# A change to a kernel

A Trainium2 kernel in Tile. Each change is traced through the code before it is run; then its result is given, and at the end why.

## The inputs

From the reference program:

~~~python
D_MODEL = 1024
BATCH = 1
SEQ = 256
DEPTH = 1
GRID_W = 64
CTX_LEN = 256
N_MOD = 6
EPS = 1e-6
MLA_HEADS = 4
MLA_Q_RANK = 256
MLA_KV_RANK = 128
MLA_NOPE = 128
MLA_ROPE = 64
MLA_V = 128
MLA_QK = MLA_NOPE + MLA_ROPE
ROPE_AXIS = MLA_ROPE // 2
ROPE_BASE = 10000.0
Q_BLOCK = 128
ML_HEADS = 4
ML_QK = 64
ML_V = 128
ML_CHUNK = 64
CONV_W = 3
FGATE_BIAS_LO = 3.0
FGATE_BIAS_HI = 6.0
MLA_COLS = MLA_Q_RANK + MLA_KV_RANK + MLA_ROPE
ML_COLS = 2 * ML_HEADS * ML_QK + 2 * ML_HEADS * ML_V + 4 * ML_HEADS
IN_COLS = MLA_COLS + ML_COLS
MIX_WIDTH = MLA_HEADS * MLA_V + ML_HEADS * ML_V
PEER_HEADS = 8
N_KEYS = 128
N_EXPERTS = N_KEYS * N_KEYS
PEER_DK = 256
PEER_DKH = PEER_DK // 2
PEER_TOPK = 16
PEER_BLOCK = 128
DEPTH_2 = 2
HEAD_DIM = 64
N_ATTN_HEADS = 8
ATTN_WIDTH = N_ATTN_HEADS * HEAD_DIM
DILATED_PATTERNS = ((128, 1), (512, 4), (2048, 16))
ROPE_THETA = 10000.0
NEG_INF = -1e30
N_DELTA_HEADS = 4
DELTA_DK = 128
DELTA_DV = 128
DELTA_K_WIDTH = N_DELTA_HEADS * DELTA_DK
def setup_inputs(seed=0):
    out = dict(first_inputs(seed))
    for name, value in second_inputs(seed + 1).items():
        if name != "x":
            out[name + "_2"] = value
    return out
def setup_inputs(seed=0):
    import zlib
    import numpy as np
    out = dict(_drawn_inputs(seed))
    spreads = {}
    factors = {'g_norm1': 8.0,
     'g_cq': 8.0,
     'g_ckv': 8.0,
     'g_qn': 8.0,
     'g_kn': 8.0,
     'b_igate': 64.0,
     'g_mlstm': 51.064,
     'g_norm2': 22.992,
     'ffn_conv_b_2': 26.751,
     'dn_norm_w_2': 8.0,
     'norm_pre_mix_2': 4.618,
     'norm_post_mix_2': 7.254,
     'norm_pre_ffn_2': 5.313,
     'norm_post_ffn_2': 7.549}
    for name, (base, spread) in spreads.items():
        noise = np.random.default_rng([zlib.crc32(name.encode()), seed]).standard_normal(out[name].shape)
        drawn = base * np.exp(spread * noise) if base else spread * noise
        out[name] = __import__('jax').numpy.asarray(drawn.astype(out[name].dtype))
    for name, factor in factors.items():
        out[name] = (out[name] * factor).astype(out[name].dtype)
    return out
~~~

## The kernel

This version passes the check below. Parts that the changes do not touch are left out, as marked.

~~~python
from contextlib import ExitStack
import ml_dtypes
import numpy as np
import concourse.bass as bass
import concourse.tile as tile
from concourse import mybir
F32 = mybir.dt.float32
F32R = mybir.dt.float32r
BF = mybir.dt.bfloat16
F16 = mybir.dt.float16
U32 = mybir.dt.uint32
AF = mybir.ActivationFunctionType
OP = mybir.AluOpType
AX = mybir.AxisListType
PSUM = bass.MemoryType.PSUM
P = 128
D = 1024
T = 256
KD = D // P
EPS = 1e-6
NEG = -1e30
MLA_H, NOPE, ROPE, QK = 4, 128, 64, 192
ML_H = 4
CH = 32
NB = T // CH
PH, NKEY, TOPK = 8, 128, 16
NJ1 = 36
LAG = 3
WS = 16384.0
PLO = 1000
GR = 82
PD = 1
GD = 0
VP = 3
NE = 1
POOLQ = 3, 7, 11, 15
POOLU = 2, 4, 6, 9, 11, 13, 16, 18, 20, 23, 25, 27, 30, 32, 34
LOS = 4
XY = 2
WARM = 15
WARM2 = 12
DLAG = 4
TAILF = 5
TAILV = 5
NRAW = 6
NWIDE = 40
AVF = 4, 6, 8, 10
TLF = 11, 12, 13, 14, 15, 16
AHEAD = 16
AH, HD = 8, 64
DH = 4
FF = 2816
NFF = FF // P
# ... lines 54 to 99 left out
    rows, cols = tt // 64, tt % 64
# ... lines 101 to 137 left out
def _fm2(w, cols):
    return np.concatenate([_fm(w, cols[:P]).reshape(P, -1), _fm(w, cols[P:]).reshape(P, -1)], 1)
def _fm(w, cols):
    w = np.asarray(w)[:, cols]
    return np.ascontiguousarray(w.reshape(-1, P, w.shape[1]).transpose(1, 0, 2))
def _col(v):
    return np.asarray(v).reshape(-1, P).T
# ... lines 145 to 151 left out
    wa = g["w_ada"][0]
# ... lines 153 to 171 left out
    eu = g["expert_u"][0].reshape(P, 64, 2, KD, P)
# ... lines 173 to 176 left out
    def add(name, m):
        VEC[name] = (sum(x.shape[1] for x in cols), m.shape[1])
        cols.append(m)
# ... lines 180 to 205 left out
        def add2(name, m):
            VEC2[name] = (sum(x.shape[1] for x in cols), m.shape[1])
            cols.append(m)
# ... lines 209 to 219 left out
class Split:
    def __init__(self, hi, lo):
        self.hi, self.lo = hi, lo
    def __getitem__(self, i):
        return Split(self.hi[i], self.lo[i])
    def r(self, pat, **k):
        return Split(self.hi.rearrange(pat, **k), self.lo.rearrange(pat, **k))
class Kern:
    def __init__(self, nc, tc, I, out, dbg=None):
        self.nc, self.tc, self.I, self.out = nc, tc, I, out
        self.dbg = dbg or {}
        self.mods = {}
        self.spool = None
        self.wide = None
    def bank(self, shape=(P, 512)):
        return self.ps.tile([P, 512], F32, tag="b", name="b")
    def mm3(self, out, L, R, start, stop):
        mm = self.nc.tensor.matmul
        mm(out, L.hi, R.hi, start=start, stop=False, skip_group_check=True)
        mm(out, L.hi, R.lo, start=False, stop=False, skip_group_check=True)
        self.lastmm = mm(out, L.lo, R.hi, start=False, stop=stop, skip_group_check=True)
    def mm(self, out, l, r, start=True, stop=True):
        self.nc.tensor.matmul(out, l, r, start=start, stop=stop, skip_group_check=True)
    def split(self, src, shape, hi="act", lo="dve"):
        d = self.SS(shape)
        self.split_into(d, src, hi, lo)
        return d
    def split_into(self, dst, src, hi="act", lo="dve"):
        nc = self.nc
        if hi == "act":
            nc.scalar.activation(dst.hi, src, AF.Copy)
        else:
            nc.vector.tensor_copy(dst.hi, src)
        e = nc.vector if lo == "dve" else nc.gpsimd
        e.tensor_tensor(dst.lo, src, dst.hi.bitcast(F32), op=OP.subtract)
    def v(self, name, i=0, n=1):
        o, m = VEC[name]
        return self.vec[:, o + i:o + i + n]
    def raw(self, src, i=0, k=1, n=1024):
        raw = self.wpool.tile([P, 1040], F32, tag="raw", name="raw", bufs=NRAW)[:, :n]
        self.nc.sync.dma_start(raw, src[:, i * n:(i + 1) * n])
        return raw if k == 1 else raw.rearrange("p (k c) -> p k c", k=k)
    def wtile(self, n):
        pool, bufs = self.spool or (self.wpool, 2)
        h = pool.tile([P, 1024], F32R, tag="wh", name="wh", bufs=bufs)
        l = pool.tile([P, 1024], F32R, tag="wl", name="wl", bufs=bufs)
        return Split(h, l)[:, :n]
    def wsplit(self, src, n=1024, **kw):
        s = self.wtile(n)
        if len(src.shape) == 3:
            s = s.r("p (k c) -> p k c", k=src.shape[1])
        self.split_into(s, src, **kw)
        return s
    def wtail(self, src):
        out = []
        for hf in range(2):
            out.append(self.SS([P, 512], "wt"))
            self.split_into(out[hf], src[:, hf * 512:(hf + 1) * 512])
        return out
    def finish(self, acc, parts):
        for b in range(2):
            for hf in range(2):
                for n, (a, w) in enumerate(parts):
                    self.mm3(acc[2 * b + hf], a[:, b * P:(b + 1) * P], w[hf], False, n == len(parts) - 1)
    def upmm(self, w, hT, out):
        for k in range(KD):
            self.mm3(out, w[:, k], hT[k], k == 0, k == KD - 1)
        return out
    def stack(self, pieces):
        n = len(pieces) * P
        out = [self.SS([P, 2, n], "st") for _ in range(KD // 2)]
        for i, src in enumerate(pieces):
            for k2, d in enumerate(out):
                self.split_into(d[:, :, i * P:(i + 1) * P], src[:, 2 * k2:2 * k2 + 2])
        return out
    def stacked(self, ws, hT, b, toks):
        pts, n = [self.bank() for _ in ws], 2 * P
        self.rowmm([(pt[:, :n], [w[k // 2][:, k % 2] for k in range(KD)]) for w, pt in zip(ws, pts)], hT, b)
        yield
        for pt in pts:
            toks.append(self.S([P, n], name="tok"))
            self.nc.scalar.activation(toks[-1], pt[:, :n], AF.Copy)
        yield
    def rowmm(self, sums, hT, b):
        o = slice(b * P, (b + 1) * P)
        for out, w in sums:
            for k in range(KD):
                self.mm(out, hT[k].hi[:, o], w[k].hi, k == 0, False)
                self.mm(out, hT[k].hi[:, o], w[k].lo, False, False)
        for out, w in sums:
            for k in range(KD):
                self.mm(out, hT[k].lo[:, o], w[k].hi, False, k == KD - 1)
    def unstack(self, toks, out):
        for b, t in enumerate(toks):
            for i in range(2):
                self.nc.tensor.transpose(out[:, i * T + b * P:i * T + (b + 1) * P], t[:, i * P:(i + 1) * P], self.ident)
    def warm(self, n):
        pw = self.bank()
        for _ in range(n):
            self.mm(pw[:, :P], self.ident, self.ident)
    def row_sums(self, out, i, n, t):
        self.mm(out[:n, :t.shape[1]], self.pick[:, 7 - i:7 - i + n], t, start=(i == 0), stop=(i == n - 1))
    def row_cols(self, out, rows):
        n, m = rows.shape
        r = self.S([n, m], name="rc")
        self.nc.scalar.activation(r, rows, AF.Copy)
        self.cols_of(out, r)
    def cols_of(self, out, r):
        n, m = r.shape
        for b in range(m // P):
            self.mm(out[:, b * n:(b + 1) * n], r[:, b * P:(b + 1) * P], self.ident[:n, :n])
    def rsqrt(self, a):
# ... lines 332 to 341 left out
        self.last = v.scalar_tensor_tensor(r, u, 5.266789859856189, q, op0=OP.add, op1=OP.mult)
        return r
    def rsqrt_cols(self, src, n, scale):
        a = self.S([P, n], name="rqa")
        self.nc.vector.tensor_scalar(a, src, scale, EPS, op0=OP.mult, op1=OP.add)
        return self.rsqrt(a)
    def bcast_row(self, out, col, start=True):
        self.mm(out, col.to_broadcast([P, P]), self.ident, start=start)
    def dump(self, name, ap):
        if name in self.dbg:
            if isinstance(ap, list):
                for i in range(4):
                    self.nc.sync.dma_start(self.dbg[name][:, i // 2, i % 2 * 512:(i % 2 + 1) * 512], ap[i])
            else:
                self.nc.sync.dma_start(self.dbg[name], ap)
    def S(self, shape, dt=F32, name="t"):
        n = (2 if dt in (BF, F16) else 4) * int(np.prod(shape[1:]))
        if self.wide is not None and 1024 < n <= 2080:
            return self.wide.tile(list(shape), dt, tag="w", name=name, bufs=NWIDE)
        c = min(c for c in self.classes if n <= c)
        return self.pool.tile(list(shape), dt, tag=f"c{c}", name=name, bufs=self.classes[c])
    def pair(self):
        t = self.R((P, 2, T), F32R)
        return Split(t[:, 0], t[:, 1])
    def SS(self, shape, name="s"):
        return Split(self.S(shape, F32R, name + "h"), self.S(shape, F32R, name + "l"))
    def build(self):
        nc, tc, I = self.nc, self.tc, self.I
        with ExitStack() as es:
            cp = self.cp = es.enter_context(tc.tile_pool(name="cp", bufs=1))
            self.vec = cp.tile(list(I["vec"].shape), F32, name="vec")
            self.ident = cp.tile([P, P], F32, name="ident")
            self.eps = cp.tile([P, 1], F32, name="eps")
            self.ones = cp.tile([P, P], F32, name="ones")
            nc.vector.memset(self.eps, EPS)
            nc.vector.memset(self.ones, 1.0)
            self.half = cp.tile([P, 2], F32, name="half")
            nc.vector.memset(self.half, 0.0)
            self.pick = cp.tile([P, 15], F32, name="pick")
# ... lines 381 to 386 left out
            self.rp = es.enter_context(tc.tile_pool(name="rp", bufs=1, side="right", reuse_waits="tile"))
            self.xpool = ExitStack()
            self.x = self.xpool.enter_context(tc.tile_pool(name="xx", bufs=1, side="right")).tile([P, 2, D], F32, name="x")
            self.X = [self.x[:, b, h * 512:(h + 1) * 512] for b in range(2) for h in range(2)]
            self.ps = es.enter_context(tc.tile_pool(name="ps", bufs=8, space=PSUM, reuse_waits="tile"))
            self.wpool = es.enter_context(tc.tile_pool(name="wp", bufs=2, reuse_waits="tile"))
            acc = self.peer(*self.block1())
            self.block2(acc)
    def R(self, shape=(P, 512), dt=F32):
        return self.rp.tile(list(shape), dt, tag="r", name="r", bufs=8)
    def block1(self):
        nc, tc, I = self.nc, self.tc, self.I
        H = ExitStack()
        hpool = H.enter_context(tc.tile_pool(name="hp", bufs=1, side="right"))
        early = ExitStack()
        epool = early.enter_context(tc.tile_pool(name="ep", bufs=1))
# ... lines 403 to 405 left out
        cx = epool.tile([P, 2, D], F32, name="cx")
        src = [cx[:, 0], cx[:, 1], self.x[:, 0], self.x[:, 1]]
# ... lines 408 to 411 left out
        s2 = self.S([P, KD, 2], name="s2")
        nc.scalar.activation(s2, cc, AF.Silu)
        self.s2 = self.cp.tile([P, KD, 32], F32, name="s2p")
# ... lines 415 to 417 left out
        for i in range(4):
            junk = epool.tile([P, D], BF, tag="junk", name="junk", bufs=2)
# ... lines 420 to 424 left out
        mod = self.mods[0] = self.cp.tile([P, 16, 2], F32, name="mod0")
        a1 = self.S([P, KD, 2], name="a1")
        LAT = slice(T, 512)
        pkv, pkr, pcq = [self.bank() for _ in range(3)]
        bg = self.cp.tile([P, 16], F32, name="bg")
        hT, ws = [], []
# ... lines 431 to 446 left out
                nc.vector.tensor_tensor(half[:, m], pv[:, 0, m], self.v("b_ada", 8 * m + c).to_broadcast([P, 2]),
                                        op=OP.add)
                nc.vector.tensor_tensor(mod[:, 8 * m + c], pv[:, 1, m], half[:, m], op=OP.add)
            nc.vector.tensor_scalar(a1[:, c], mod[:, 8 + c], 1.0, self.v("g1", c), op0=OP.add, op1=OP.mult)
        def feature(c):
# ... lines 452 to 454 left out
            h = Split(self.R(dt=F32R), hpool.tile([P, 512], F32R, name=f"hTl{c}"))
            h32 = epool.tile([P, 512], F32, tag="h32", name="h32", bufs=3)
# ... lines 457 to 465 left out
        def latents(c):
            for w, o in ws[:2]:
                self.mm3(o, w[:, c], hT[c], c == 0, c == KD - 1)
        def weight(i, f, o):
            w = self.SS([P, 1024], "w1").r("p (k c) -> p k c", k=KD)
            self.split_into(w, self.raw(I["w1"][i], f, KD))
            ws.append((w, o))
# ... lines 473 to 490 left out
        self.pool = b1.enter_context(tc.tile_pool(name="b1", bufs=1, reuse_waits="tile"))
        self.classes = {128: 36, 512: 6, 1024: 18, 2048: 16, 4096: 8, 8192: 4}
        def proj(i, f, sl, out, w=None):
            if w is None:
                w = self.wsplit(self.raw(I["w1"][i], f, KD))
            for k in range(KD):
                self.mm3(out, w[:, k], hT[k][:, sl], k == 0, k == KD - 1)
        mix = self.SS([P, 8, T], "mix")
        ml = {}
        def lane_in():
# ... lines 501 to 531 left out
            def values():
                vS = ml["v"] = self.S([P, 4, 512], name="vS")
                pvs = [self.bank() for _ in range(4)]
                for hf in range(2):
                    for k2 in range(2):
                        w = self.wsplit(self.raw(I["w1"][4 + hf], k2, 2))
                        for i in range(4):
                            for k in range(2):
                                kk = hf * 4 + k2 * 2 + k
                                self.mm3(pvs[i], hT[kk][:, i * P:(i + 1) * P], w[:, k], kk == 0, kk == KD - 1)
                        yield
# ... lines 543 to 545 left out
            def forget():
                ml["dec"] = yield from self.decays(gate)
            yield from self.glanes(forget(), values())
            og = ml["og"] = self.S([P, ML_H, T], name="og")
            for hf in range(2):
                po = self.bank()
                for f in range(2):
                    proj(6 + hf, f, LAT, po[:, f * T:(f + 1) * T])
                    yield
                nc.scalar.activation(og[:, 2 * hf:2 * hf + 2], po.rearrange("p (f t) -> p f t", f=2), AF.Sigmoid)
            for h in range(ML_H):
                nc.vector.tensor_scalar(og[:, h], og[:, h], self.v("gml", h), None, op0=OP.mult)
            yield
        def lane():
            yield from lane_in()
            H.close()
            late = ExitStack()
            self.lp = late.enter_context(tc.tile_pool(name="lp", bufs=1, side="right", reuse_waits="tile"))
            yield from self.mlstm(ml, mix, half)
            late.close()
        def ada():
            for part in (1, 2):
                for _ in self.ada_steps(part):
                    yield
                    yield
        ys = []
        def project(k2):
            for k in range(2):
                w = self.wsplit(self.raw(I["w_out"][k2], k))
                kk = 2 * k2 + k
                for i in range(4):
                    b, hf = divmod(i, 2)
                    self.mm3(ys[i], mix[:, kk, b * P:(b + 1) * P], w[:, hf * 512:(hf + 1) * 512], kk == 0, kk == 7)
                yield
        def half():
            ys.extend(self.bank() for _ in range(4))
            yield from project(0)
            yield from project(1)
        self.lanes(self.mla(pkv, pkr, pcq, mix), lane(), ada())
        self.dump("mixh", mix.hi.bitcast(F32))
        self.dump("mixl", mix.lo.bitcast(F32))
        gb = self.row(self.mods[1], 0, [self.R() for _ in range(2)])
        parts = []
        for k2 in (2, 3):
            for k in range(2):
                w = self.SS([P, D], "wt")
                self.split_into(w, self.raw(I["w_out"][k2], k))
                parts.append((mix[:, 2 * k2 + k], [w[:, :512], w[:, 512:]]))
        self.finish(ys, parts)
        b1.close()
        return ys, gb
    def row(self, mod, m0, gb):
        for hf in range(2):
            pb = self.bank()
            for i in range(4):
                self.bcast_row(pb[:, i * P:(i + 1) * P], mod[:, m0 + hf * 4 + i, 0:1])
            self.nc.scalar.activation(gb[hf], pb, AF.Copy)
        return gb
    def join(self, ys, row, post, out=None, scale=None, bias=None, pair=None, early=None):
        nc = self.nc
        hT = None if out is not None else [pair() for _ in range(KD)]
        def squares(src):
            ss = self.S([P, 2], name="jss")
            for hf in range(2):
                self.mark = nc.scalar.activation(self.S([P, 512], BF, name="jj"), src[hf], AF.Square,
                                                 scale=1.0 / 32.0, accum_out=ss[:, hf:hf + 1])
            return ss
        def rs_of(ss):
            a = self.S([P, 1], name="jtt")
            nc.vector.tensor_scalar(a, ss[:, 0:1], ss[:, 1:2], EPS, op0=OP.add, op1=OP.add)
            return self.rsqrt(a)
        def update(b):
            y, xs, ts = ys[2 * b:2 * b + 2], self.X[2 * b:2 * b + 2], []
            if post:
                ss = squares(y)
            for hf in range(2):
                ts.append(self.S([P, 512], name="jt"))
                nc.vector.tensor_tensor(ts[hf], y[hf], row[hf], op=OP.mult)
            if post:
                rs = rs_of(ss)
            yield
            for hf in range(2):
                if post:
                    self.last = nc.vector.scalar_tensor_tensor(xs[hf], ts[hf], rs, xs[hf], op0=OP.mult, op1=OP.add)
                else:
                    self.last = nc.vector.tensor_tensor(xs[hf], ts[hf], xs[hf], op=OP.add)
                if out is not None:
                    nc.sync.dma_start(out[b * P:(b + 1) * P, hf * 512:(hf + 1) * 512], xs[hf])
            yield
        def norm(b):
            rs = rs_of(squares(self.X[2 * b:2 * b + 2]))
            yield
            dgs.append(self.S([P, P], name="jdg"))
            self.mark = nc.scalar.activation(dgs[b], self.ident, AF.Copy, scale=rs)
            yield
        def features(b):
            xs, o, low = self.X[2 * b:2 * b + 2], slice(b * P, (b + 1) * P), []
            for c in range(KD):
                pt = self.bank()[:, :P]
                self.mm(pt, xs[c // 4][:, c % 4 * P:(c % 4 + 1) * P], dgs[b])
                self.mark = nc.scalar.activation(hT[c].hi[:, o], pt, AF.Copy if bias is None else AF.Identity,
                                                 bias=0.0 if bias is None else bias[:, c:c + 1],
                                                 scale=scale[:, c:c + 1])
                low.append(pt)
            yield
            for c, pt in enumerate(low):
                if c == LOS:
                    yield
                hi, lo = hT[c].hi[:, o], hT[c].lo[:, o]
                if bias is None:
                    nc.vector.scalar_tensor_tensor(lo, pt, scale[:, c:c + 1], hi.bitcast(F32),
                                                   op0=OP.mult, op1=OP.subtract)
                else:
                    h32 = self.S([P, P], name="h32")
                    nc.vector.tensor_scalar(h32, pt, scale[:, c:c + 1], bias[:, c:c + 1], op0=OP.mult, op1=OP.add)
                    nc.vector.tensor_tensor(lo, h32, hi.bitcast(F32), op=OP.subtract)
            yield
        after = self.tc.issue_after
        dgs = []
        u0, u1, n0, n1, f0, f1 = update(0), update(1), norm(0), norm(1), features(0), features(1)
        next(u0)
        next(u0)
        if out is not None:
            with after(self.last.ins):
                next(u1)
                next(u1)
            return None
        next(n0)
        with after(self.last.ins), after(self.mark.ins):
            next(u1)
        with after(self.mark.ins):
            next(n0)
        next(u1)
        with after(self.last.ins):
            next(f0)
            if early is not None:
                next(f0)
                e = early(hT)
            else:
                self.warm(WARM)
            with after(self.mark.ins):
                next(n1)
        if early is None:
            for _ in f0:
                pass
        else:
            with after(self.last.ins):
                for _ in f0:
                    pass
            next(e)
            with after(self.last.ins), after(self.mark.ins):
                next(e)
        next(n1)
        for _ in f1:
            pass
        return hT
    def peer(self, ys, gb):
        nc, tc, I = self.nc, self.tc, self.I
        st = ExitStack()
        pool = st.enter_context(tc.tile_pool(name="pe", bufs=1, reuse_waits="tile"))
        a2 = pool.tile([P, KD], F32, name="a2")
        nc.vector.scalar_tensor_tensor(a2, self.mods[2][:, 0:8, 0], 1.0, self.v("g2", 0, 8), op0=OP.add, op1=OP.mult)
        pre = self.wsplit(self.raw(I["w_pq"][0], 0, KD))
        nt = ExitStack()
        self.pool = nt.enter_context(tc.tile_pool(name="nt", bufs=1, side="right", reuse_waits="tile"))
        self.classes = {128: 24, 512: 4, 1024: 4, 2048: 4}
        hT = self.join(ys, gb, False, scale=a2, bias=self.mods[1][:, 8:16, 0], pair=self.pair)
        self.dump("x1", self.x)
        xs = nc.dram_tensor("x_wait", [P, 2 * D], F32).ap()
        for i in range(4):
            nc.sync.dma_start(xs[:, i * 512:(i + 1) * 512], self.X[i])
        nt.close()
        self.xpool.close()
        IJ = pool.tile([P, 2, T], F16, name="IJ")
        W2 = pool.tile([P, 2, T], F16, name="W2")
        io32 = pool.tile([P, P], F32, name="io32")
        nc.sync.dma_start(io32, I["iota"])
        iota = pool.tile([P, P, 4], F16, name="iota")
        nc.vector.tensor_copy(iota, io32[:, :, None].to_broadcast([P, P, 4]))
        g1s = st.enter_context(tc.tile_pool(name="g1", bufs=1, reuse_waits="tile"))
        H1 = g1s.tile([P, NJ1, T], F32, name="H1")
        tk = ExitStack()
        tp = tk.enter_context(tc.tile_pool(name="tk", bufs=1, reuse_waits="tile"))
        def up(j, lo):
            w = self.wsplit(self.raw(I["eu"][j // 2], j % 2), lo=lo).r("p (k c) -> p k c", k=KD)
            return self.upmm(w, hT, self.bank()[:, :T])
        def first():
            for j in range(NJ1):
                pa = up(j, "pool" if j in POOLU else "dve")
                self.last = self.lastmm
                nc.scalar.activation(H1[:, j], pa, AF.Gelu)
                yield
        skey = tp.tile([P, 16, NKEY], F32, name="skey")
        nc.sync.dma_start(skey, I["skey"])
        SV = tp.tile([P, 2, 2 * PH, TOPK], F32, name="SV")
        SI = tp.tile([P, 2, 2 * PH, TOPK], U32, name="SI")
        def second():
            ch = self.choose(tp, SV, SI, IJ, W2)
            for hp in range(16):
                w = pre
                if hp:
                    w = self.wsplit(self.raw(I["w_pq"][hp // 2], hp % 2, KD), lo="pool" if hp in POOLQ else "dve")
                pq = self.bank()
                for k in range(KD):
                    self.mm3(pq[:, :T], w[:, k], hT[k], k == 0, k == KD - 1)
                q = tp.tile([P, T], F32, tag="pq", name="pq", bufs=2)
                nc.scalar.activation(q, pq[:, :T], AF.Copy)
                yield
                sc = self.bank()
                for b in range(2):
                    self.mm(sc[:, b * P:(b + 1) * P], q[:, b * P:(b + 1) * P], skey[:, hp])
                for b in range(2):
                    o = (hp % 2, hp // 2 * 2 + b)
                    self.top16(tp, sc[:, b * P:(b + 1) * P], SV[:, o[0], o[1]], SI[:, o[0], o[1]])
                if hp % 2:
                    yield
                    next(ch)
                if hp % 4 == 3:
                    yield
                    next(ch)
                    yield
                    next(ch)
            next(ch)
            self.rest = ch
        self.spool = tp, 4
        self.lanes(second(), first())
        with self.tc.issue_after(self.last.ins):
            for _ in self.rest:
                pass
# ... lines 775 to 779 left out
        g2s = g2.enter_context(tc.tile_pool(name="g2", bufs=1, reuse_waits="tile"))
        H2 = g2s.tile([P, NKEY - NJ1, T], F32, name="H2")
        K1 = lambda shape, dt: pool.tile(shape, dt, tag="k2", name="k1", bufs=6)
        def Hj(j):
            return H1[:, j] if j < NJ1 else H2[:, j - NJ1]
        pend, cols, toks = [], NJ1, 0
        def drain():
            nonlocal toks
            pg, ts = pend.pop(0)
            pv = pg.rearrange("p (t j) -> p j t", t=4)
            nc.vector.scalar_tensor_tensor(H1[:, :, ts], pv[:, :NJ1], 1.0 / WS, H1[:, :, ts], op0=OP.mult, op1=OP.mult)
            m = cols - NJ1
            if m:
                nc.vector.scalar_tensor_tensor(H2[:, :m, ts], pv[:, NJ1:cols], 1.0 / WS, H2[:, :m, ts],
                                               op0=OP.mult, op1=OP.mult)
            if cols < NKEY:
                nc.scalar.activation(H2[:, m:, ts], pv[:, cols:], AF.Copy, scale=1.0 / WS)
            toks = ts.stop
        def prepare(t0):
            ts = slice(t0, t0 + 4)
            B = [P, P, 4]
            oo = pool.tile([P, 2, P, 4], F16, tag="k2", name="oo", bufs=6)
            ow = pool.tile([P, 2, P, 4], F16, tag="k2", name="ow", bufs=6)
            for i in (1, 0):
                nc.vector.tensor_tensor(oo[:, i], iota, IJ[:, i, None, ts].to_broadcast(B), op=OP.is_equal)
            for h in range(2):
                nc.gpsimd.tensor_tensor(ow[:, h], oo[:, 1], W2[:, h, None, ts].to_broadcast(B), op=OP.mult)
            ready.append((oo, ow, ts))
        def group():
            oo, ow, ts = ready.pop(0)
            pg = self.bank()
            for i in range(4):
                for h in range(2):
                    self.mm(pg[:, i * P:(i + 1) * P], oo[:, 0, :, i], ow[:, h, :, i], start=h == 0, stop=h == 1)
            pend.append((pg, ts))
            if len(pend) > LAG:
                drain()
        order = list(range(NJ1, NKEY)) + list(range(NJ1))
        parted = []
        def part(j):
            hb = K1([P, 2, T], F32R)
            hh = Split(hb[:, 0], hb[:, 1])
            self.split_into(hh, Hj(j))
            parted.append(hh)
        n, ready = 0, []
        for j in range(NJ1, NKEY):
            while n < 64 and n * GR < (j + 1 - NJ1 - GD) * 64:
                prepare(4 * n)
                n += 1
            pa = up(j, "dve" if j % PLO else "pool")
            if toks:
                ga = K1([P, T], F32)
                nc.scalar.activation(ga[:, :toks], pa[:, :toks], AF.Gelu)
                nc.vector.tensor_tensor(Hj(j)[:, :toks], ga[:, :toks], Hj(j)[:, :toks], op=OP.mult)
            if toks < T:
                nc.scalar.activation(Hj(j)[:, toks:], pa[:, toks:], AF.Gelu)
            cols = j + 1
            while len(ready) > (PD if n < 64 else 0):
# ... lines 838 to 843 left out
        self.X = [self.R() for _ in range(4)]
# ... lines 845 to 847 left out
        for n, j in enumerate(order):
            if j == 0:
                g2.close()
                self.wide = self.wpools.enter_context(tc.tile_pool(name="wd", bufs=1, side="right",
# ... lines 852 to 869 left out
    def top16(self, tp, src, val, idx):
        nc = self.nc
        n = src.shape[1]
        m = tp.tile([P, n], F32, tag=f"tm{n}", name="tm", bufs=2)
        nc.vector.max(val[:, 0:8], src)
        nc.vector.max_index(idx[:, 0:8], val[:, 0:8], src)
        nc.vector.match_replace(m, val[:, 0:8], src, -3.0e38)
        nc.vector.max(val[:, 8:16], m)
        nc.vector.max_index(idx[:, 8:16], val[:, 8:16], m)
    def choose(self, tp, SV, SI, IJ, W2):
        nc = self.nc
        n = 4 * TOPK
        io32 = tp.tile([P, TOPK, n], F16, name="io32")
        io16 = tp.tile([P, TOPK], F32, name="io16")
        nc.sync.dma_start(io16, self.I["iota"][:, 0:TOPK])
        nc.vector.tensor_copy(io32, io16[:, :, None].to_broadcast([P, TOPK, n]))
        best = tp.tile([P, 2 * PH, TOPK], F32, name="best")
        pos = tp.tile([P, 2 * PH, TOPK], U32, name="pos")
        ijw = tp.tile([P, 3, 2, PH, TOPK], F32, name="ijw")
# ... lines 889 to 892 left out
        T2 = lambda nm, dt=F32, m=1: tp.tile([P, m, n] if m > 1 else [P, n], dt, tag=nm, name=nm, bufs=2)
        v = nc.vector
        for h in range(PH):
            cand = tp.tile([P, 2, o], F32, tag="cand", name="cand", bufs=2)
            hb = slice(2 * h, 2 * h + 2)
            for a0, a1, w, at in stairs:
                B = [P, 2, a1 - a0, w]
# ... lines 900 to 925 left out
            sif = tp.tile([P, 2 * TOPK, 4], F16, tag="sif", name="sif", bufs=2)
            v.tensor_copy(sif.rearrange("p (q c) g -> p q g c", q=2), SI[:, :, hs])
            yield
            eq = tp.tile([P, 2, TOPK, n], F16, tag="eq", name="eq", bufs=1)
            B = [P, 2, TOPK, n]
# ... lines 931 to 941 left out
        B = [P, 2 * PH, TOPK]
        e = tp.tile(B, F32, name="ex")
        nc.vector.tensor_tensor(e, best, best[:, :, 0:1].to_broadcast(B), op=OP.subtract)
        nc.scalar.activation(e, e, AF.Exp)
        sm = tp.tile([P, 2 * PH], F32, name="sm")
        nc.vector.tensor_reduce(sm, e, axis=AX.X, op=OP.add)
        rc = tp.tile([P, 2 * PH], F32, name="rc")
# ... lines 949 to 953 left out
        for b in range(2):
# ... lines 955 to 960 left out
            hi = tp.tile([P, P], F32, tag="whi", name="whi", bufs=2)
# ... lines 962 to 965 left out
    def glanes(self, *gens):
        gens = list(gens)
        while gens:
            for g in list(gens):
                try:
                    next(g)
                except StopIteration:
                    gens.remove(g)
            yield
    def lanes(self, *gens):
        for _ in self.glanes(*gens):
            pass
    def pipe(self, units, depth=1):
        live = []
        for u in units:
            live.append(u)
            next(u)
            yield
            if len(live) > depth:
                for _ in live.pop(0):
                    yield
        for u in live:
            for _ in u:
                yield
    def ada_steps(self, part):
        nc = self.nc
        pa = self.bank()
        for k in range(KD):
            for j in range(4):
                if j % 2 == 0:
                    wa = self.raw(self.I["w_ada"][part - 1, k], j // 2)
                nc.tensor.matmul(pa[32 * j:32 * j + 32], self.s2[:, k], wa[:, j % 2 * 512:(j % 2 + 1) * 512],
                                 start=(k == 0), stop=(k == KD - 1), tile_position=(0, 32 * j),
                                 skip_group_check=True)
            yield
        rows = self.cp.tile([P, 512], F32, tag="arow", name="arow")
        nc.scalar.activation(rows, pa, AF.Copy)
        pt = self.bank()
        for q in range(4):
            nc.tensor.transpose(pt[:, q * P:(q + 1) * P], rows[:, q * P:(q + 1) * P], self.ident)
        mod = self.cp.tile([P, 16, 2], F32, name=f"mod{part}")
        pv = pt.rearrange("p (q j r) -> p j q r", q=4, j=4)
        bias = self.v("b_ada", part * 16, 16).rearrange("p (j q) -> p j q", j=4)
        mv = mod.rearrange("p (j q) c -> p j q c", j=4)
        for c in range(2):
            nc.vector.tensor_tensor(mv[:, :, :, c], pv[:, :, :, c], bias, op=OP.add)
        self.mods[part] = mod
        yield
    def decays(self, gate):
        nc, I = self.nc, self.I
        mseq = self.S([P, 14 * P], name="mseq")
        nc.sync.dma_start(mseq, I["mseq"])
        pm = self.S([P, 12 * NB], name="pm")
        nc.sync.dma_start(pm, I["pm"])
# ... lines 1020 to 1031 left out
        nc.scalar.activation(t[3], t[2], AF.Ln)
        nc.vector.scalar_tensor_tensor(t[4], t[2], -1.0, t[1], op0=OP.add, op1=OP.subtract)
        nc.vector.reciprocal(t[5], t[2])
        nc.vector.tensor_tensor(t[4], t[4], t[5], op=OP.mult)
        nc.vector.tensor_tensor(t[3], t[3], t[4], op=OP.subtract)
        lf = self.S(sh, name="lfr")
        nc.vector.scalar_tensor_tensor(lf, z, 0.0, t[3], op0=OP.min, op1=OP.subtract)
        yield
        ig = gate[:, :, 0:8]
# ... lines 1041 to 1093 left out
    def mlstm(self, ml, mix, half):
# ... lines 1095 to 1098 left out
        def unit(h, blk):
# ... lines 1100 to 1102 left out
            S = self.bank()
# ... lines 1104 to 1121 left out
            for d in range(2):
                E = Dms[d]
# ... lines 1124 to 1133 left out
            if blk == 0:
                PTs[h] = [self.lp.tile([P, 4, T], F32, tag="PT", name="PT", bufs=4) for d in range(2)]
            PT = PTs[h]
# ... lines 1137 to 1151 left out
        yield from self.pipe([unit(h, blk) for h in range(ML_H) for blk in range(2)])
# ... lines 1153 to 1167 left out
        yield from self.glanes(tail(), half())
    def transpose_scaled(self, Pm, col, dst, tq, alt=False):
        nc = self.nc
        n = Pm.shape[1] // P
# ... lines 1172 to 1175 left out
        pt = self.bank()
        for sc in range(n):
            nc.tensor.transpose(pt[:, sc * P:(sc + 1) * P], Pm[:, sc * P:(sc + 1) * P], self.ident)
        pv = pt[:, :n * P].rearrange("p (s t) -> p s t", s=n)
# ... lines 1180 to 1183 left out
    def rope(self, t, n, tab, perm):
        nc = self.nc
        pr = self.bank()
        self.mm(pr[:, :n], perm, t)
        sw = self.S([P, n], name="sw")
        nc.vector.tensor_tensor(sw, pr[:, :n], tab[:, n:], op=OP.mult)
        nc.vector.tensor_tensor(t, t, tab[:, :n], op=OP.mult)
        nc.vector.tensor_tensor(t, t, sw, op=OP.add)
    def mla(self, pkv, pkr, pcq, mix):
        nc, I = self.nc, self.I
# ... lines 1194 to 1206 left out
        nc.scalar.activation(ckv, pkv, AF.Copy, scale=self.v("gckv"))
# ... lines 1208 to 1305 left out
        def unit(h, blk):
# ... lines 1307 to 1314 left out
            S = self.bank()
# ... lines 1316 to 1328 left out
            PT = PTs[h]
# ... lines 1330 to 1337 left out
        yield from self.pipe([unit(h, blk) for h in range(MLA_H) for blk in range(2)])
    def v2(self, name, i=0, n=1):
        o, m = VEC2[name]
        return self.vec2[:, o + i:o + i + n]
    def block2(self, ys):
        nc, tc, I = self.nc, self.tc, self.I
        st = ExitStack()
        self.pool = st.enter_context(tc.tile_pool(name="b2", bufs=1, reuse_waits="tile"))
        self.classes = {128: 40, 512: 8, 1024: 34, 4096: 3}
        row, post = self.gb, False
        K = self.K = {}
        for l in range(2):
            self.vec2 = self.pool.tile(list(I[f"vec2{l}"].shape), F32, tag="vec2", name="vec2", bufs=2)
# ... lines 1351 to 1357 left out
    def post_row(self, l, i):
        t = self.S([P, D], name="post")
        self.nc.sync.dma_start(t, self.I[f"post{l}"][i:i + 1, :].to_broadcast([P, D]))
        return [t[:, :512], t[:, 512:]]
    def const(self, name):
        if name not in self.K:
            t = self.K[name] = self.pool.tile(list(self.I[name].shape), F32, name="k" + name)
            self.nc.sync.dma_start(t, self.I[name])
        return self.K[name]
    def values_piece(self, l):
        sb = self.raw(self.I[f"wv{l}"], len(self.avw) // 2, 2, 1040)
        for k in range(2):
            self.avw.append(self.split(sb[:, k], [P, 520]))
    def mixer(self, l, ys, row, post):
        nc, tc, I = self.nc, self.tc, self.I
        pre = self.wsplit(self.raw(I[f"wi{l}"][0], 0, KD))
# ... lines 1374 to 1376 left out
        def values(hT, b):
            pv, h = [self.bank() for _ in range(2)], 260
            self.rowmm([(pv[i][:, :h], [w[:, i * h:(i + 1) * h] for w in avw]) for i in range(2)], hT, b)
            yield
            nc.vector.tensor_copy(gate[:, b], pv[1][:, 512 - h:h])
            nc.scalar.activation(av[:, b, :h], pv[0][:, :h], AF.Copy)
            nc.scalar.activation(av[:, b, h:], pv[1][:, :512 - h], AF.Copy)
            yield
        hT = self.join(ys, row, post, scale=self.v2("npm", 0, 8), pair=lambda: self.SS([P, T], "h"),
                       early=lambda hT: values(hT, 0))
        self.dump(f"xi{l}", self.X)
        def proj(i, f, out, w=None):
            if w is None:
                w = self.wsplit(self.raw(I[f"wi{l}"][i], f, KD), lo="pool" if f else "dve")
            self.upmm(w, hT, out)
        for _ in values(hT, 1):
# ... lines 1393 to 1431 left out
    def project(self, l, k2, mix, out):
        for k in range(2):
            w = self.wsplit(self.raw(self.I[f"wo{l}"][k2], k))
            kk = 2 * k2 + k
            for i in range(4):
                b, hf = divmod(i, 2)
                self.mm3(out[i], mix[kk][:, b * P:(b + 1) * P], w[:, hf * 512:(hf + 1) * 512], kk == 0, kk == 7)
            yield
    def attn(self, l, av, proj, mix, out):
# ... lines 1441 to 1458 left out
        PT = {}
        def unit(pr, blk):
# ... lines 1461 to 1463 left out
            E = self.S([P, 2, T], name="aE")
            for a in range(2):
                S = self.bank()
# ... lines 1467 to 1503 left out
        yield from self.glanes(heads(1), self.pipe([unit(pr, blk) for pr in range(2) for blk in range(2)], 2))
        out.extend(self.bank() for _ in range(4))
        yield from self.glanes(self.pipe([unit(pr, blk) for pr in range(2, 4) for blk in range(2)], 2),
                               self.project(l, 0, mix, out))
        for _ in range(XY):
            yield
        yield from self.project(l, 1, mix, out)
    def delta(self, c, gate, zg, mix):
# ... lines 1512 to 1515 left out
        W = lambda n, s=[P, 4, P]: self.S(s, name=n)
# ... lines 1517 to 1610 left out
        QK = decT
# ... lines 1612 to 1644 left out
        for lev in range(1, 7):
            Z = []
# ... lines 1647 to 1688 left out
        R = W("dR")
# ... lines 1690 to 1722 left out
        for i in range(2):
# ... lines 1724 to 1731 left out
            yield
    def ffn(self, l, ys, row):
        nc, I = self.nc, self.I
        def piece(f, g):
            return self.raw(I[f"fi{l}"][f], g, KD)
        ws, toks = [self.stack([piece(f, g) for g in range(2)]) for f in range(NE)], ([], [])
        hT = self.join(ys, row, True, scale=self.v2("npf", 0, 8), pair=lambda: self.SS([P, T], "h"),
                       early=lambda hT: self.stacked(ws, hT, 0, toks[0]))
        for _ in self.stacked(ws, hT, 1, toks[1]):
            pass
        self.dump(f"xm{l}", self.X)
        def up(f):
            pu = self.bank()
            if f < NE:
                self.unstack([t[f] for t in toks], pu)
            for g in range(2 if f >= NE else 0):
                with self.tc.issue_after(self.mark.ins):
                    w = self.wsplit(piece(f, g))
                self.upmm(w, hT, pu[:, g * T:(g + 1) * T])
            u = self.S([P, 2, T], name="u")
            for g in range(2):
                i = g * NFF + f
                src = pu[:, g * T:(g + 1) * T]
                nc.scalar.activation(u[:, g], src, AF.Identity, scale=self.v2("fc", 2 * 44 + i), bias=self.v2("fb", i))
                for j in (1, 2):
                    nc.vector.scalar_tensor_tensor(u[:, g, j:], src[:, :T - j], self.v2("fc", (2 - j) * 44 + i),
                                                   u[:, g, j:], op0=OP.mult, op1=OP.add)
            nc.scalar.activation(u[:, 0], u[:, 0], AF.Gelu_apprx_tanh)
            nc.gpsimd.tensor_tensor(u[:, 0], u[:, 0], u[:, 1], op=OP.mult)
            return self.split(u[:, 0], [P, T])
        acc = []
        def down(f, a):
            w = self.wsplit(self.raw(I[f"fo{l}"][f // 2], f % 2))
            for i in range(4):
                b, hf = divmod(i, 2)
                self.mm3(acc[i], a[:, b * P:(b + 1) * P], w[:, hf * 512:(hf + 1) * 512], f == 0, False)
        pend, tail = [], []
        def ahead(n):
            while len(tail) < min(n, TAILF):
                f = NFF - TAILF + len(tail)
                tail.append(self.wtail(self.raw(I[f"fo{l}"][f // 2], f % 2)))
# ... lines 1773 to 1787 left out
_OUT = ((1, T, D), "float32")
def kernel(**inputs):
    import concourse.bacc as bacc
    from concourse.bass_utils import run_bass_kernel_spmd
    arrays = host(inputs)
    nc = bacc.Bacc("TRN2", target_bir_lowering=False, num_devices=1)
    I = {k: nc.dram_tensor("in_" + k, v.shape, mybir.dt.from_np(v.dtype), kind="ExternalInput").ap()
         for k, v in arrays.items()}
    out = nc.dram_tensor("out_0_dram", _OUT[0], mybir.dt.from_np(np.dtype(_OUT[1])), kind="ExternalOutput").ap()
    with tile.TileContext(nc) as tc:
        Kern(nc, tc, I, out).build()
    r = run_bass_kernel_spmd(nc, [{"in_" + k: v for k, v in arrays.items()}], core_ids=[0])
    return r.results[0]["out_0_dram"]
~~~

## The check

Each version is built for the chip and then run in the instruction-level simulator with its race detector on. The run must end, and the outputs must be finite and agree with the reference within bounds. A version can fail by a data race, a semaphore race, a deadlock, NaN or inf, wrong values, a read of memory that it has not written, or a refusal by the build. The simulator fills memory that was never written with NaN and refuses most reads of bytes that still belong to an earlier tile. Tile gives a tile its slot at its first write; tiles of one tag take their slots in the order in which the code first writes them, while other ready work may be reordered; a deadlock over slots is found when the kernel is built.

## Change 1, to the kernel above

~~~diff
--- before.py
+++ after.py
@@ -564,8 +564,8 @@
             yield from self.mlstm(ml, mix, half)
             late.close()
         def ada():
-            for part in (1, 2):
-                for _ in self.ada_steps(part):
+            for steps in (self.ada_steps(1), self.ada_half(0)):
+                for _ in steps:
                     yield
                     yield
         ys = []
@@ -601,7 +601,7 @@
                 self.bcast_row(pb[:, i * P:(i + 1) * P], mod[:, m0 + hf * 4 + i, 0:1])
             self.nc.scalar.activation(gb[hf], pb, AF.Copy)
         return gb
-    def join(self, ys, row, post, out=None, scale=None, bias=None, pair=None, early=None):
+    def join(self, ys, row, post, out=None, scale=None, bias=None, pair=None, early=None, fill=None):
         nc = self.nc
         hT = None if out is not None else [pair() for _ in range(KD)]
         def squares(src):
@@ -670,6 +670,8 @@
                 next(u1)
                 next(u1)
             return None
+        if fill is not None:
+            return self.join_filled(hT, scale, bias, fill, u1, n0, n1, dgs)
         next(n0)
         with after(self.last.ins), after(self.mark.ins):
             next(u1)
@@ -699,6 +701,56 @@
         for _ in f1:
             pass
         return hT
+    def join_filled(self, hT, scale, bias, fill, u1, n0, n1, dgs):
+        nc, after = self.nc, self.tc.issue_after
+        pts = []
+        def turn(b):
+            xs = self.X[2 * b:2 * b + 2]
+            for g in range(2):
+                pts.append(self.bank())
+                for i in range(4):
+                    c = 4 * g + i
+                    self.mm(pts[-1][:, i * P:(i + 1) * P], xs[g][:, i * P:(i + 1) * P], dgs[b])
+        def src(b, c):
+            return pts[2 * b + c // 4][:, c % 4 * P:(c % 4 + 1) * P]
+        def upper(b, cs):
+            for c in cs:
+                self.mark = nc.scalar.activation(hT[c].hi[:, b * P:(b + 1) * P], src(b, c), AF.Identity,
+                                                 bias=bias[:, c:c + 1], scale=scale[:, c:c + 1])
+        def lower(b):
+            o = slice(b * P, (b + 1) * P)
+            for c in range(KD):
+                h32 = self.S([P, P], name="h32")
+                self.last = nc.vector.tensor_scalar(h32, src(b, c), scale[:, c:c + 1], bias[:, c:c + 1],
+                                                    op0=OP.mult, op1=OP.add)
+                nc.gpsimd.tensor_tensor(hT[c].lo[:, o], h32, hT[c].hi[:, o].bitcast(F32), op=OP.subtract)
+        next(n0)
+        with after(self.last.ins), after(self.mark.ins):
+            next(u1)
+        with after(self.mark.ins):
+            next(n0)
+        next(u1)
+        turn(0)
+        upper(0, range(3))
+        with after(self.last.ins), after(self.mark.ins):
+            next(n1)
+        for _ in range(4):
+            next(fill)
+        with after(self.mark.ins):
+            upper(0, range(3, 6))
+        with after(self.last.ins):
+            lower(0)
+        with after(self.mark.ins):
+            next(n1)
+        turn(1)
+        with after(self.mark.ins):
+            upper(0, range(6, 8))
+            upper(1, range(KD))
+        for _ in range(4):
+            next(fill)
+        with after(self.last.ins):
+            lower(1)
+        return hT
     def peer(self, ys, gb):
         nc, tc, I = self.nc, self.tc, self.I
         st = ExitStack()
@@ -706,10 +758,19 @@
         a2 = pool.tile([P, KD], F32, name="a2")
         nc.vector.scalar_tensor_tensor(a2, self.mods[2][:, 0:8, 0], 1.0, self.v("g2", 0, 8), op0=OP.add, op1=OP.mult)
         pre = self.wsplit(self.raw(I["w_pq"][0], 0, KD))
+        pre2 = self.wsplit(self.raw(I["eu"][0], 0)).r("p (k c) -> p k c", k=KD)
+        fill = self.ada_half(1)
         nt = ExitStack()
         self.pool = nt.enter_context(tc.tile_pool(name="nt", bufs=1, side="right", reuse_waits="tile"))
         self.classes = {128: 24, 512: 4, 1024: 4, 2048: 4}
-        hT = self.join(ys, gb, False, scale=a2, bias=self.mods[1][:, 8:16, 0], pair=self.pair)
+        hT = self.join(ys, gb, False, scale=a2, bias=self.mods[1][:, 8:16, 0], pair=self.pair,
+                       fill=fill)
+        marks = self.mark.ins, self.last.ins
+        def behind(n, make):
+            if n > 3:
+                return make()
+            with self.tc.issue_after(marks[0]), self.tc.issue_after(marks[1]):
+                return make()
         self.dump("x1", self.x)
         xs = nc.dram_tensor("x_wait", [P, 2 * D], F32).ap()
         for i in range(4):
@@ -721,13 +782,17 @@
         io32 = pool.tile([P, P], F32, name="io32")
         nc.sync.dma_start(io32, I["iota"])
         iota = pool.tile([P, P, 4], F16, name="iota")
-        nc.vector.tensor_copy(iota, io32[:, :, None].to_broadcast([P, P, 4]))
+        with self.tc.issue_after(marks[1]):
+            nc.vector.tensor_copy(iota, io32[:, :, None].to_broadcast([P, P, 4]))
         g1s = st.enter_context(tc.tile_pool(name="g1", bufs=1, reuse_waits="tile"))
         H1 = g1s.tile([P, NJ1, T], F32, name="H1")
         tk = ExitStack()
         tp = tk.enter_context(tc.tile_pool(name="tk", bufs=1, reuse_waits="tile"))
         def up(j, lo):
-            w = self.wsplit(self.raw(I["eu"][j // 2], j % 2), lo=lo).r("p (k c) -> p k c", k=KD)
+            w = pre2
+            if j:
+                w = behind(j, lambda: self.wsplit(self.raw(I["eu"][j // 2], j % 2), lo=lo))
+                w = w.r("p (k c) -> p k c", k=KD)
             return self.upmm(w, hT, self.bank()[:, :T])
         def first():
             for j in range(NJ1):
@@ -744,7 +809,8 @@
             for hp in range(16):
                 w = pre
                 if hp:
-                    w = self.wsplit(self.raw(I["w_pq"][hp // 2], hp % 2, KD), lo="pool" if hp in POOLQ else "dve")
+                    w = behind(hp, lambda: self.wsplit(self.raw(I["w_pq"][hp // 2], hp % 2, KD),
+                                                       lo="pool" if hp in POOLQ else "dve"))
                 pq = self.bank()
                 for k in range(KD):
                     self.mm3(pq[:, :T], w[:, k], hT[k], k == 0, k == KD - 1)
@@ -757,9 +823,12 @@
                 for b in range(2):
                     o = (hp % 2, hp // 2 * 2 + b)
                     self.top16(tp, sc[:, b * P:(b + 1) * P], SV[:, o[0], o[1]], SI[:, o[0], o[1]])
+                if hp == 3:
+                    next(fill)
                 if hp % 2:
                     yield
-                    next(ch)
+                    with self.tc.issue_after(marks[1]):
+                        next(ch)
                 if hp % 4 == 3:
                     yield
                     next(ch)
@@ -803,7 +872,7 @@
             for i in (1, 0):
                 nc.vector.tensor_tensor(oo[:, i], iota, IJ[:, i, None, ts].to_broadcast(B), op=OP.is_equal)
             for h in range(2):
-                nc.gpsimd.tensor_tensor(ow[:, h], oo[:, 1], W2[:, h, None, ts].to_broadcast(B), op=OP.mult)
+                nc.vector.tensor_tensor(ow[:, h], oo[:, 1], W2[:, h, None, ts].to_broadcast(B), op=OP.mult)
             ready.append((oo, ow, ts))
         def group():
             oo, ow, ts = ready.pop(0)
@@ -1011,6 +1080,30 @@
             nc.vector.tensor_tensor(mv[:, :, :, c], pv[:, :, :, c], bias, op=OP.add)
         self.mods[part] = mod
         yield
+    def ada_half(self, hf):
+        nc = self.nc
+        n = 2 * P
+        pa = self.bank()
+        for k in range(KD):
+            wa = self.raw(self.I["w_ada"][1, k], hf)
+            for j in range(4):
+                nc.tensor.matmul(pa[32 * j:32 * j + 32, :n], self.s2[:, k], wa[:, j * n:(j + 1) * n],
+                                 start=(k == 0), stop=(k == KD - 1), tile_position=(0, 32 * j),
+                                 skip_group_check=True)
+            yield
+        rows = self.cp.tile([P, 512], F32, tag="arow", name="arow")[:, :n]
+        nc.scalar.activation(rows, pa[:, :n], AF.Copy)
+        pt = self.bank()
+        for q in range(2):
+            nc.tensor.transpose(pt[:, q * P:(q + 1) * P], rows[:, q * P:(q + 1) * P], self.ident)
+        if hf == 0:
+            self.mods[2] = self.cp.tile([P, 16, 2], F32, name="mod2")
+        pv = pt[:, :n].rearrange("p (q j r) -> p j q r", q=2, j=4)
+        bias = self.v("b_ada", 32 + 8 * hf, 8).rearrange("p (j q) -> p j q", j=4)
+        mv = self.mods[2][:, 8 * hf:8 * hf + 8].rearrange("p (j q) c -> p j q c", j=4)
+        for c in range(2):
+            nc.vector.tensor_tensor(mv[:, :, :, c], pv[:, :, :, c], bias, op=OP.add)
+        yield
     def decays(self, gate):
         nc, I = self.nc, self.I
         mseq = self.S([P, 14 * P], name="mseq")
~~~

### Trace

1. The diff, hunk by hunk.
   - `ada()`: runs `ada_steps(1)`, then `ada_half(0)`, in place of parts 1 and 2.
   - `join`: gains `fill`. After `next(u0)` twice it hands over to `join_filled`.
   - `join_filled`: four PSUM banks `pts`, `hT` hi halves by ScalarE, `h32` by VectorE (class 512), `hT` lo halves by GpSimd, and eight steps of `fill`.
   - `peer`: `pre2` (tags `wh`/`wl`, `raw`), `fill = ada_half(1)`, `marks`, `behind`.
   - `iota` copy, `up`, `second`: ordering edges, `pre2` for j = 0, and the ninth `next(fill)` at `hp == 3`.
   - `prepare`: the `ow` product moves from GpSimd to VectorE.
   - `ada_half(hf)`: one bank `pa`, eight `raw` tiles, `arow`, one bank `pt`, half of `mods[2]`.

2. Does `ada_half` compute the same numbers as `ada_steps(2)`? In the old code column j*512+q*128+p went to `mod[p, 4j+q]`. In the new code half hf loads columns hf*1024 to hf*1024+1023, and j*256+q*128+p goes to index 8*hf+2j+q. For hf=1, j=3, q=1 that is 15, column 1024+768+128 = 1920 = 15*128. The bias starts at 32+8*hf, and the old one at 2*16 = 32. The transposed bank holds q*128+32j+r, and `"p (q j r) -> p j q r"` with q=2, j=4 gives r=32. The values agree.

3. Are the two halves of `mods[2]` written before they are read? Half 0 runs in `lanes`, and `a2` reads indices 0:8 after it. A generator of eight yields plus one more: `join_filled` calls `next(fill)` 4+4 times for k = 0..7, and the ninth call at `hp == 3` evacuates `pa` and writes 8:16. The printed lines show no earlier read of 8:16; the lines around the later row are left out.

4. `pa` matmuls: four column tiles write partitions 32j..32j+31, columns 0..255 of one bank, each with `start=(k == 0)`. The Trainium skill's PSUM page says a first matmul clears bits over the bank in the quadrants it writes, so the four groups, in four quadrants, do not disturb one another.

5. PSUM count: `ys` 4, `pts` 2, `pa` 1 gives 7 while b=1 of `ys` is still live; `pts[2:]` would make 9, but `ys[0:2]` are released by the first update, which is traced earlier and waits on none of these. In the lanes `pa` is one of 8 held while `pq`, `sc` and the `up` banks use the other seven. That leaves room.

6. Weights: `pre` and `pre2` fill the two `wpool` slots of `wh`/`wl`. The next `wsplit` on printed lines comes after `self.spool = tp, 4`, so it takes `tp` slots. `pre2` is read by `up(0, ...)` alone, with `I["eu"][0]`, index 0, which is what j = 0 asked for before. `behind` calls its lambda at once, so `hp` and `j` are bound correctly.

7. `ow` on VectorE: fp16 operands in SBUF, `oo[:, 1]` written by the loop above on the same engine and tracked as a dependency. Legal. GpSimd in `lower` reads `h32` and `hT`, both SBUF, never `pts`, so the rule against GpSimd touching PSUM is kept.

8. `join_filled` is now run by hand for who writes hi before lo reads it. `hT` is fresh: `self.pair()` makes eight `R((P, 2, T), F32R)` tiles with hi at `t[:, 0]` and lo at `t[:, 1]`.
   - `upper(0, range(3))` writes hi, columns 0..127, for c = 0, 1, 2.
   - `upper(0, range(3, 6))` writes c = 3, 4, 5.
   - `lower(0)` loops `for c in range(KD)`, that is c = 0..7, with `nc.gpsimd.tensor_tensor(hT[c].lo[:, o], h32, hT[c].hi[:, o].bitcast(F32), op=OP.subtract)`.
   - `upper(0, range(6, 8))` is traced only after `lower(0)`, the last `next(n1)` and `turn(1)`.
   So at c = 6 and c = 7 does anything write hi columns 0..127 first?

9. The candidates are checked. `pair` only creates the tile. `upper(0, range(3))` and `upper(0, range(3, 6))` stop at 5. `upper(1, ...)` writes columns 128..255 and comes later. `features(0)`, the former writer, is created in `join` but never advanced on this path, and its old order wrote all eight hi parts before any lo part. Nothing writes `hT[6].hi[:, 0:128]` before the subtraction.

10. Can scheduling rescue it? Dependencies come from the traced order: the subtraction is recorded as a read and the later activation as a write after that read, so the activation is made to wait for the subtraction. The order is therefore fixed the wrong way on every schedule. `after` adds edges to `mark`, the activation for c = 5, and to earlier instructions, which does not help.

11. What do the bytes hold? The `r` tag has 8 slots of 2048 bytes in `rp`, which lived through `block1` as the hi parts of its `hT` and as `gb`. The slot for `hT[6]` is taken at its first write, which is this very subtraction writing lo. Its hi half at that point still carries bytes of an earlier `r` tile. The simulator refuses such a read.

12. Slots elsewhere: `h32` uses 4 slots for 8 tiles per block, each freed by its GpSimd subtraction, which in the traced order waits on nothing later, so no cycle forms. `R` needs eight pairs beside the two `gb` tiles; the last two wait for the `gb` reads in `update(1)`, traced before `turn(0)`, so these come free.

13. Weighing: one fault was found, in `lower(0)` at c = 6 and 7, certain on every schedule. It is met when GpSimd runs that subtraction, before wrong values could reach an output. The stale owner of the slot makes a refused read the likeliest form, ahead of NaN or merely wrong low parts. The forecast is a failure by reading unwritten or stale bytes.

Verdict before the run: it reads memory that it has not written, or goes out of bounds (chance of passing: 3 in 100).

### Result

The version read memory that it had not written, or went out of bounds.

~~~text
RuntimeError: Attempt to read data for sbuf tensor r_2428 (id: 433) accessed memory that's potentially conflicting with
  - r_2315 (line 396, 
~~~

## Trying a fix

Steps 8 to 11 found this fault. The refused read of `r_2428` is likely the hi half of `hT[6]`, first tile past `range(3, 6)`; `r_2315` would be its slot's earlier owner. Line 396 belongs to `r_2315`, and the message is cut there.

~~~diff
--- before.py
+++ after.py
@@ -738,5 +738,5 @@
             next(fill)
         with after(self.mark.ins):
-            upper(0, range(3, 6))
+            upper(0, range(3, KD))
         with after(self.last.ins):
             lower(0)
@@ -745,5 +745,4 @@
         turn(1)
         with after(self.mark.ins):
-            upper(0, range(6, 8))
             upper(1, range(KD))
         for _ in range(4):
~~~

All eight hi parts of block 0 now precede `lower(0)`, as block 1 already had. The last two `r` slots need only the `gb` reads in `update(1)`, traced earlier. Class 512 has 4 slots for `jdg` and `h32`; every `h32` of block 0 can be freed before the second `jdg`, so no cycle appears. What remains is a second fault that the early stop hid, perhaps around the late half of `mods[2]` in left-out lines. Chance of passing: 88 in 100.

The patched version passed the check.

The run confirms that block 0 now passes with all eight `hi` parts written first; the patched version was not run on a chip. This cures the fault and keeps the change, but gives up part of its staging: ScalarE issues the activations for c = 6 and 7 before the second `jdg` activation. The run does not show which instruction made the refused read, and it tests no other hunk alone.

## Why change 1 failed

The rule stated with the check decides the case: most reads of bytes that still belong to an earlier tile are refused, and this one was. Before the change, `features` wrote all eight `hi` parts of a block before it computed any `lo` part, which protected these reads.

By the code a chip would be harmed too (not run): `lo` would be computed from stale bytes, and `mm3` multiplies by it.

The trace in hindsight. The forecast before the change's run was right. Steps 8 and 9 decided it, by listing which c each `upper` call writes before `lower(0)`; step 11 foresaw the stale owner.

Step 10 is false in "`mark`, the activation for c = 5" for the two instructions it concerns. `lower(0)` stands under `with after(self.last.ins)`, set in `rsqrt` through `v` (VectorE by its name; the line that sets it is left out), so its GpSimd subtractions get no edge. The activations for 6 and 7 get an edge to the `jdg` activation of the last `next(n1)`, not to c = 5. The conclusion stands.

Step 12 is incomplete in "`h32` uses 4 slots": the `jdg` tiles share class 512, as the forecast of the try counts.

The pass of the patched version bears out steps 2 to 7 for the simulator as far as the check reaches, with step 3 still resting on left-out lines.

To carry over. When a loop over chunks is cut into stages, list for each stage the indices already written and compare them with the indices the next consumer reads; a traced read before its write fixes the wrong order under dependency tracking.
